# A change to a kernel

A Trainium2 kernel in raw Bass. Each change is traced through the code before it is run; then its result is given, and at the end why.

## The inputs

From the reference program:

~~~python
D_MODEL = 1024
BATCH = 1
SEQ = 512
DEPTH = 1
HEAD_DIM = 64
N_HEADS_A = 4
N_HEADS_C = 4
N_HEADS_D = 4
CONV_CH = 4 * HEAD_DIM
CONV_K = 3
MIX_WIDTH = (N_HEADS_A + N_HEADS_C + N_HEADS_D) * HEAD_DIM + CONV_CH
N_GROUPS = MIX_WIDTH // HEAD_DIM
BLOCK = 128
CMP_LEN = 32
CMP_STRIDE = 16
CMP_HIDDEN = 256
SEL_BLOCK = 64
N_SELECT = 16
NSA_WINDOW = 512
N_NSA_BRANCH = 3
DILATED_CONFIGS = ((128, 1), (512, 4), (2048, 16))
D_FF = -(-(8 * D_MODEL) // (3 * 256)) * 256
A_COLS = N_HEADS_A * HEAD_DIM + 6 * HEAD_DIM + N_NSA_BRANCH * N_HEADS_A
IN_COLS = A_COLS + 3 * CONV_CH + 3 * N_HEADS_C * HEAD_DIM + 3 * N_HEADS_D * HEAD_DIM
NEG_INF = -1e30
FORCE_SCORE = 1e6
RMS_EPS = 1e-6
DEPTH_2 = 4
N_MIXERS = 4
N_A = (DEPTH_2 + 3) // 4
N_B = (DEPTH_2 + 2) // 4
N_C = (DEPTH_2 + 1) // 4
N_D = DEPTH_2 // 4
A_HEADS = 4
A_DV = D_MODEL // A_HEADS
A_DK = A_DV // 2
A_CHUNK = 64
A_IN = 2 * A_HEADS * A_DK + 2 * A_HEADS * A_DV + 2 * A_HEADS
B_HEAD_DIM = 64
B_WINDOW = 128
def setup_inputs(seed=0):
    out = dict(first_inputs(seed))
    for name, value in second_inputs(seed + 1).items():
        if name != "x":
            out[name + "_2"] = value
    return out
def setup_inputs(seed=0):
    import zlib
    import numpy as np
    out = dict(_drawn_inputs(seed))
    spreads = {}
    factors = {'g_q_nsa': 8.0,
     'g_k_cmp': 8.0,
     'g_k_slc': 8.0,
     'g_k_win': 8.0,
     'pe_k_cmp': 6.171,
     'g_q_dil': 8.0,
     'g_k_dil': 6.82,
     'g_out': 3.294,
     'g_ffn': 4.542,
     'ada_b_2': 5.364,
     'mlstm_norm_2': 64.0,
     'swa_sinks_2': 8.0,
     'hgrn_lower_bounds_2': 5.836,
     'hgrn_norm_2': 8.0,
     'diff_norm_2': 31.824}
    for name, (base, spread) in spreads.items():
        noise = np.random.default_rng([zlib.crc32(name.encode()), seed]).standard_normal(out[name].shape)
        drawn = base * np.exp(spread * noise) if base else spread * noise
        out[name] = jnp.asarray(drawn.astype(out[name].dtype))
    for name, factor in factors.items():
        out[name] = (out[name] * factor).astype(out[name].dtype)
    return out
~~~

## The kernel

This version passes the check below. Parts that the changes do not touch are left out, as marked.

~~~python
from collections import namedtuple
from contextlib import ExitStack, contextmanager
import numpy as np
import concourse.bass as bass
import concourse.mybir as mybir
F32 = mybir.dt.float32
F32R = mybir.dt.float32r
I32 = mybir.dt.int32
ACT = mybir.ActivationFunctionType
ALU = mybir.AluOpType
AX_X = mybir.AxisListType.X
P = 128
S = 512
D = 1024
DT = D // P
HD = 64
FF = 2816
FT = FF // P
TT = S // P
SLOT = 8 * P
RING = 4
LEAD = 4
EARLY = 3
ADA_RING = 2
CMP_LEN, CMP_STRIDE = 32, 16
NCMP = (S - CMP_LEN) // CMP_STRIDE + 1
NSA_HEADS = 4
NEG = -1e30
BIG = 3e38
ALPHA = 8 ** 0.25
LAYERS = 4
PARTS = ["first", 0, 1, 2, 3]
LAM_INIT = [0.8 - 0.6 * float(np.exp(-0.3 * i)) for i in range(LAYERS)]
ROPE_THETA = 500000.0
SCALE = HD ** -0.5
SLOPES = [2.0 ** -(i + 1) for i in range(8)]
SLOPES_A, SLOPES_D = SLOPES[0::2], SLOPES[1::2]
W_IN_COLS = np.cumsum([0, 256, 64, 64, 64, 64, 64, 64, 12, 256, 256, 256, 256, 256, 256, 256, 256, 256])
(C_QA, C_KC, C_VC, C_KS, C_VS, C_KW, C_VW, C_GT, C_CB, C_CC, C_CU,
 C_QC, C_KCC, C_VCC, C_QD, C_KD, C_VD) = (int(v) for v in W_IN_COLS[:-1])
FIRST_TILES = ([C_QA, C_QA + P, C_CB, C_CB + P, C_QC, C_QC + P, C_QD, C_QD + P, C_KC, C_KS, C_KW,
                C_CC, C_CC + P, C_CU, C_CU + P, C_KCC, C_KCC + P, C_KD, C_KD + P])
FIRST_VALUES = [C_VCC, C_VCC + P, C_VD, C_VD + P]
MLSTM_TILES = [c for h in range(4) for c in (h * P, 512 + h * P)]
MLSTM_VALUES = [1024 + j * P for j in range(8)]
SWA_ORDER = [8, 0, 1, 2, 3, 4, 5, 6, 7]
SWA_TILES = [j * P for j in SWA_ORDER]
SWA_VALUES = [9 * P]
HGRN_TILES = [j * P for j in range(16)]
HGRN_VALUES = [2048 + j * P for j in range(8)]
DIFF_ORDER = [*range(8, 16), *range(8)]
DIFF_TILES = [j * P for j in DIFF_ORDER]
DIFF_VALUES = [2048 + j * P for j in range(8)]
VALUES_AND_BLOCKS = "bbvbbbvbbbvv"
TILE_ORDER = {1: SWA_ORDER, 3: DIFF_ORDER}
ROPE_PARTNER = [*range(8, 16), *range(8), *range(16, 32)]
IN_PROJ = {"first": (FIRST_TILES, FIRST_VALUES), 0: (MLSTM_TILES, MLSTM_VALUES), 1: (SWA_TILES, SWA_VALUES),
# ... lines 58 to 64 stand in the diff
    counted = {}
    for step in HG_STEPS:
        for hd, lv in step:
            if lv in levels:
                counted[hd, lv] = len(counted) + 1
    return counted
def hg_tiles(level):
    apart = max(HG_WIDTH[level], 32) if level > 5 else 0
# ... lines 73 to 81 stand in the diff
NORM_SUMS = {"first": 7, 0: 2, 3: 0}
NORM_COLS = {"in": 2 * TT, "first": 2 * TT, 0: TT, 2: TT, 3: TT}
NORM_EARLY = {"in": 4, "first": 7, 0: 3, 2: 6, 3: 6}
NORM_SPREAD = {"first": (2, 4), 0: (4, 5), 2: (4, 5), 3: (4, 5)}
COLS = {}
def _columns():
    at = 0
    for name, width in [("g_mix", 8), ("g_ffn", 8), ("g_out", 8), ("g_q_nsa", 1), ("g_k_slc", 1), ("g_k_win", 1),
                        ("g_k_cmp", 1), ("g_q_dil", 1), ("g_k_dil", 1), ("conv_w", 6), ("pe", 32), ("gate_w", 96),
                        ("b_gate", 12), ("w2", 256), ("ada_b", 192), ("ln_g", 64), ("ln_b", 64),
                        ("mlstm_gw", 64), ("mlstm_b", 2), ("mlstm_norm", 8), ("sinks", 16), ("lower", 32),
                        ("hgrn_norm", 8), ("diff_norm", 1), ("diff_lambda", 256)]:
        COLS[name] = (at, width)
        at += width
    return at
NCOLS = _columns()
KEPT = {"ident": 128, "ones": 128, "block64": 128, "eps6": 1, "tiny": 1, "eps6_32": 1, "eps5": 1}
LAYER_CONST = 1024
BIG_CONST = 3 * S
def constants():
    p, f = np.arange(P)[:, None], np.arange(P)[None, :]
    u = np.arange(S)[None, :]
    ident = (p == f).astype(np.float32)
    kept = np.concatenate([ident, np.ones((P, P)), (p // HD == f // HD) / HD, np.full((P, 1), 1e-6),
                           np.full((P, 1), 1e-19), np.full((P, 1), 32 * 32 * 1e-6), np.full((P, 1), 1e-5)], 1).astype(np.float32)
    dist = p + (S - P) - u
    causal = np.where(dist >= 0, 0.0, NEG)
    mult = (dist <= 128).astype(int) + (dist % 4 == 0) + (dist % 16 == 0)
    logmult = np.where((dist >= 0) & (mult > 0), np.log(np.maximum(mult, 1)) / SCALE, NEG)
    big = np.concatenate([dist, causal, logmult], 1).astype(np.float32)
    layer = np.zeros((5, P, LAYER_CONST), np.float32)
    t = np.arange(TT)[:, None] * P
    dc = (p[:, :, None] + t[None]) - (np.arange(NCMP) * CMP_STRIDE + CMP_LEN - 1)[None, None, :]
    dc = dc.reshape(P, TT * NCMP)
    layer[0, :, 0:124] = dc
    layer[0, :, 124:248] = dc >= 0
    layer[0, :, 248:372] = np.where(dc >= 0, 0.0, NEG)
    layer[0, :, 384:512] = p >= f
    layer[0, :, 512:640] = p < f
    layer[0, :, 640:768] = np.where(p < f, 0.0, NEG)
    layer[0, :, 768:896] = (p % 32 == 16 * (f // HD))
    layer[1, :, 768:896] = layer[4, :, 768:896] = layer[3, :, 896:] = (p % 32 == 0)
    for h in range(4):
        layer[1, h, h * P:(h + 1) * P] = 1.0
    layer[1, :, 512:640] = np.where(p <= f, 0.0, -NEG)
    inv = np.zeros((P, 1), np.float32)
    for b in (0, HD):
        for j in range(16):
            inv[b + j, 0] = np.float32(-1.0 if j < 8 else 1.0) * np.float32(ROPE_THETA) ** np.float32(-(j % 8) * 2.0 / 16)
    band = (P + p) - np.arange(2 * P)[None, :]
    for at in (2, 4):
        layer[at, :, 128:129] = inv
    layer[2, :, 256:512] = np.where((band >= 0) & (band < 128), 0.0, NEG)
    row, late = p % 32, f[:, 0:32]
    layer[3, :, 0:32] = row == late
    for lv in range(1, 6):
        b = 1 << (lv - 1)
        layer[3, :, lv * 32:(lv + 1) * 32] = (row // (2 * b) == late // (2 * b)) & (row % (2 * b) < b) & (late % (2 * b) >= b)
    layer[4, :, 256:768] = causal
    return kept, big, layer
PARTS_SPLIT = 3 * DT + FT
def mix_steps(part):
# ... lines 144 to 166 left out
def stream_length(parts):
    n = 0
    for part in parts:
        tiles, values = IN_PROJ[part]
        n += len(tiles) + len(values) + n_gates(part) + (8 if part == "first" else 0) + DT + 2 * FT + 3 * DT
    return n
def program(nc, xT, wstream, ada, cond, cols, kept, bigc, layerc, pos, yT, parts):
    slots_total = stream_length(parts)
    ctx = ExitStack()
    with ctx:
        base = 16512
        top = [0]
        def place(name, shape, dt, at=None):
# ... lines 180 to 197 left out
        kp = place("kept", [P, sum(KEPT.values())], F32)
# ... lines 199 to 220 left out
        for name, at, more in (("first", s1, h_at + 5 * S), ("late", big + 13312, big + 13312 + 3104)):
# ... lines 222 to 270 left out
        bank = [ctx.enter_context(nc.psum_tensor(f"bank{b}", [P, S], F32)) for b in range(8)]
# ... lines 272 to 316 left out
        names = ["const_loaded", "layer_const_loaded", "pos_loaded", "hi_done", "lo_done", "slot_used", "lin_free", "value_done",
# ... lines 318 to 322 left out
                 "gate_out", "blk_ready", "blk_hi_done", "blk_lo_done", "cmp_raw", "cmp_turned", "cmp_hidden", "cmp_act", "cmp_mm", "cmp_sq",
# ... lines 324 to 334 left out
        def job(q, k, width, bias_ap, values, sink=None, off=0, new_sink=False):
            return dict(q=q, k=k, w=width, bias=bias_ap, v=values, sink=sink, off=off, new_sink=new_sink)
# ... lines 337 to 438 left out
        def _(sp):
# ... lines 440 to 494 left out
            for at, part in enumerate(parts):
                tiles, values = IN_PROJ[part]
# ... lines 497 to 500 left out
                load_slots(len(tiles) + len(values) + n_gates(part))
# ... lines 502 to 513 left out
        def _(pool):
# ... lines 515 to 527 left out
            def hgrn():
                pool.wait_ge(sm.hg_ready, 1)
                for s, step in enumerate(HG_STEPS):
# ... lines 531 to 539 left out
                    if s in HG_LOW:
                        low(n["slot"])
                        n.add(slot=1)
            def input_low(tile, scaled, chunks=range(DT)):
                for c in chunks:
# ... lines 545 to 578 left out
            for at, part in enumerate(parts):
                tiles, values = IN_PROJ[part]
                inputs = len(tiles) + len(values) + n_gates(part) + (8 if part == "first" else 0)
# ... lines 582 to 613 left out
                if part == 2:
                    low_to(first_slot + len(tiles) + len(values) + LEAD)
# ... lines 616 to 624 left out
        def _(pe):
# ... lines 626 to 636 left out
            def m_tile(k, mt, i, step, mt_step, hi, lo, chunks, parts_from=None):
# ... lines 638 to 640 left out
                for s, m in enumerate(chunks):
                    if parts_from is not None:
                        pe.wait_ge(sm.part_lo, parts_from + c0 + m)
                    slot_products(k + s, i, step,
                                  [(bank[mt % 4][:, 0:hi.shape[2]], c, hi[:, c0 + c, :], lo[:, c0 + c, :])
                                   for c in range(m)], s == 0, s == len(chunks) - 1)
# ... lines 647 to 652 left out
            def linear(tiles, hi, lo, chunks, after_second=None):
                k, mt, per = n["slot"], n["mt"], len(chunks)
                done = 0
                if mt < 4:
                    for q in range(4):
                        m_tile(k + q * per, mt + q, 0, 0, 0, hi, lo, chunks)
# ... lines 659 to 662 left out
                if count:
                    with loop(pe, count) as i:
                        for q in range(4):
                            m_tile(k + (done + q) * per, mt + done + q, i, 4 * per, 4, hi, lo, chunks)
                for q in range(done + 4 * count, tiles):
                    m_tile(k + q * per, mt + q, 0, 0, 0, hi, lo, chunks)
# ... lines 669 to 732 left out
            def residual_tiles(done, hi, lo, chunks, sums, parts_from=None):
                k, mt, per = n["slot"], n["mt"], len(chunks)
                summed = 0
                for q in range(done, DT + 1):
                    if q < DT:
                        m_tile(k + (q - done) * per, mt + q - done, 0, 0, 0, hi, lo, chunks,
# ... lines 739 to 1019 left out
            def stick_breaking():
# ... lines 1021 to 1036 left out
                def values(hd):
                    e, b = hd % 2, HD * (hd % 2)
                    wait(pe, sm.st_out, hd - 1)
                    pe.wait_ge(sm.st_attn, hd + 1)
                    for j in range(TT):
                        op = mm(bank[6 + e][b:b + HD, j * P:S], first_v[:, j, hd * HD:(hd + 1) * HD],
                                st_z[e][:, SO[j]:SO[j] + CW[j]], start=j == 0, stop=j == TT - 1)
                    op.then_inc(sm.st_pv, 1)
# ... lines 1045 to 1052 left out
                values(0)
                scores(3)
                values(1)
                suffixes(2)
                suffixes(3)
                values(2)
                values(3)
# ... lines 1060 to 1067 left out
            def gate_piece(g, out, chunks):
                k = n["slot"] + g
                if chunks[0] == 0:
                    wait(pe, sm.gate_kept, n["gate"] + g)
                    pe.wait_ge(sm.lo_done, k + 1)
                r = k % RING
                for c in chunks:
                    mm(out, w_hi[r][:, c, :], h_hi[:, c, :], start=c == 0, stop=False)
                    mm(out, w_hi[r][:, c, :], h_lo[:, c, :], start=False, stop=False)
                    op = mm(out, w_lo[r][:, c, :], h_hi[:, c, :], start=False, stop=c == DT - 1)
                if chunks[-1] == DT - 1:
                    op.then_inc(sm.slot_used, 1)
# ... lines 1080 to 1083 left out
                        for at, row in ((0, 4), (16, 6)):
                            op = turn(bank[4][:, at + 4 * t:at + 4 * t + 4], ml_r[0:4, row, t * P:(t + 1) * P],
                                      ident[0:4, 0:4])
                    op.then_inc(sm.ml_turn, 1)
            score_at = [bank[1][:, 0:512], bank[3][:, 0:384], bank[4][:, 0:256], bank[3][:, 384:512]]
            def mlstm():
                items = out_norms(0)
                pe.wait_ge(sm.ml_w, 1)
                def scores(hd):
                    q, k = proj[:, 2 * hd, :], proj[:, 2 * hd + 1, :]
                    wait(pe, sm.ml_a, hd)
                    mm(bank[0][:, :], lc[0:4, hd * P:(hd + 1) * P], ml_r[0:4, 5, :], start=True, stop=True)
                    for j in range(TT):
                        op = mm(score_at[j], k[:, j * P:(j + 1) * P], q[:, j * P:S], start=True, stop=True)
                    op.then_inc(sm.ml_spread, 1)
                scores(0)
                for g in range(2):
                    gate_piece(g, bank[5][:, :], range(DT))
                for hd in range(4):
                    a = ml_a[hd % 2]
                    if hd < 3:
                        scores(hd + 1)
                    pe.wait_ge(sm.ml_a, hd + 1)
                    if hd == 3:
                        pe.wait_ge(sm.ml_ms, 1)
                    for t in range(TT):
                        for j in range(t + 1):
                            at = CO[j] + (t - j) * P
                            op = mm(ml_den[:, 4 * hd + t:4 * hd + t + 1], a[:, at:at + P], one, start=j == 0, stop=j == t)
                    op.then_inc(sm.ml_den, 1)
                    if hd == 3:
                        pe.wait_ge(sm.gate_kept, n["gate"] + 8)
                        for t in range(2):
                            out_spread(0, items, t)
                    wait(pe, sm.ml_out, 2 * hd)
                    for e in range(2):
                        for j in range(TT):
                            op = mm(bank[6 + e][:, j * P:S], ml_v[:, j, hd * 256 + e * P:hd * 256 + (e + 1) * P],
                                    a[:, CO[j]:CO[j] + CW[j]], start=j == 0, stop=j == TT - 1)
                        op.then_inc(sm.ml_num, 1)
                    if hd < 3:
                        gate_piece(2 * hd + 2, bank[5][:, :], range(DT))
                        if hd == 2:
                            pe.wait_ge(sm.ml_dd, 1)
                        group_sum(0, items, hd)
                        gate_piece(2 * hd + 3, bank[5][:, :], range(DT))
                n.add(slot=8, gate=8)
            def hgrn():
                def values(hd):
                    pe.wait_ge(sm.hg_unpacked, hd + 1)
                    pe.wait_ge(sm.hg_diag, HG_DIAG[hd, 7])
                    pe.wait_ge(sm.hg_wide, 2 * hd + 2)
                    wait(pe, sm.hg_out, hd - 1)
                    wait(pe, sm.g_kept, hd - 1)
                    for j in range(TT):
                        op = mm(bank[6 + hd % 2][:, j * P:S], hg_v[:, j, hd * P:(hd + 1) * P],
                                hg_p[hd % 2][:, j, 0:CW[j]], start=j == 0, stop=j == TT - 1)
                    op.then_inc(sm.hg_pv, 1)
                items = out_norms(2)
                pe.wait_ge(sm.hg_ready, 1)
                for s, step in enumerate(HG_STEPS):
                    if s - 1 in HG_SQUARE:
# ... lines 1146 to 1157 stand in the diff
                        if lv >= 2:
                            pe.wait_ge(sm.hg_early, HG_K[hd, lv])
                        if lv == 9:
                            wait(pe, sm.hg_wide, 2 * hd)
                            for j in range(2):
                                op = mm(bank[2][:, j * 256:(j + 1) * 256], kk[:, j * P:(j + 1) * P], qq[:, 256:S],
                                        start=True, stop=True)
                        elif lv == 8:
                            wait(pe, sm.hg_wide, 2 * hd - 1)
                            for j in (0, 2):
                                op = mm(bank[0][:, j * 64:j * 64 + P], kk[:, j * P:(j + 1) * P],
                                        qq[:, (j + 1) * P:(j + 2) * P], start=True, stop=True)
                        else:
                            m = HG_SLOT[hd, lv]
                            if m > 3:
                                user = HG_USER[m - 3]
                                if user in HG_PUT:
                                    pe.wait_ge(sm.hg_put, HG_PUT[user])
                                else:
                                    pe.wait_ge(sm.hg_diag, HG_DIAG[user])
                            for early, late, width in hg_tiles(lv):
                                row, at = early % P, late if lv > 5 else early // P * 32
                                op = mm(bank[3 + m % 3][row:row + width, at:at + width], kk[:, early:early + width],
                                        qq[:, late:late + width], start=True, stop=True)
                        op.then_inc(sm.hg_mm, 1)
                n.add(slot=8, gate=8)
                values(7)
                for t in range(2):
                    out_spread(2, items, t)
            def ffn(sums):
                early_tiles()
                linear(2 * FT - EARLY, h_hi, h_lo, [8])
                residual_tiles(0, hid_hi, hid_lo, [8, 8, 6], sums, parts_from=n["part"])
                n.add(part=FT)
            pe.wait_ge(sm.const_loaded, 48)
            for at, part in enumerate(parts):
                tiles, values = IN_PROJ[part]
                n.add(lc=2 if part == "first" else 1)
                if part == "first":
                    first_tile()
                    first_gates()
                    root_spread()
                    turn(bank[7][:, 0:P], rt[0][:, 0:P], ident).then_inc(sm.rms_turned, 1)
                    linear(len(tiles) - 1, h_hi, h_lo, [8], gate_turns)
                else:
                    early_tiles()
                    if part == 0:
                        mlstm_gates()
                    linear(len(tiles) - EARLY, h_hi, h_lo, [8])
                if part == "first":
                    first_values()
                else:
                    value_tiles(len(values), mlstm_rows if part == 0 else None)
                pe.wait_ge(sm.layer_const_loaded, 16 * n["lc"])
                pe.wait_ge(sm.lin_free, n["mt"])
                if part == "first":
                    first_mixer()
                elif part == 0:
                    mlstm()
                elif part == 1:
                    idle_products(6, 2)
                    pe.wait_ge(sm.mix_ready, n["mix"] + 1)
                    attention(swa_units(), AT["late"], side=(6,), dense=6)
# ... lines 1221 to 1237 left out
        def _(act):
# ... lines 1239 to 1407 left out
            def first_projections():
# ... lines 1409 to 1411 left out
                fn(gates, gates, ACT.Sigmoid).then_inc(sm.gate_out, 1)
# ... lines 1413 to 1471 left out
                        group_squares("first", items, step // 2)
                    elif step == 14:
                        act.wait_ge(sm.att_out, 3 * TT)
                        group_squares("first", items, 6)
                    elif step == 17:
                        group_root("first", items, 0)
                attention(dil_units(), AT["first"], between)
            def rope_tables():
                n.add(rt=1)
                for f in range(2):
                    act.wait_ge(sm.rope_ang, 2 * n["rt"] - 1 + f)
                    fn(rope_cs[:, 1 - f, :], rope_cs[:, 1 - f, :], ACT.Sin).then_inc(sm.rope_ready, 1)
            def gate_evicted(g, at, out, function):
                act.wait_ge(sm.slot_used, n["slot"] + 1)
                fn(at, out, function).then_inc(sm.gate_kept, 1)
                split_ahead(1)
            def mlstm_gates():
                split_ahead(8)
                act.wait_ge(sm.ml_pre, 1)
                link(fn(ml_r[0:4, 2, :], ml_r[0:4, 1, :], ACT.Abs))
                link(fn(ml_r[0:4, 2, :], ml_r[0:4, 2, :], ACT.Exp, scale=-1.0))
                fn(ml_r[0:4, 2, :], ml_r[0:4, 2, :], ACT.Ln, bias=1.0).then_inc(sm.ml_log, 1)
                split_ahead(2)
                act.wait_ge(sm.ml_pre, 2)
                fn(ml_r[0:4, 6, :], ml_r[0:4, 2, :], ACT.Exp, scale=-1.0).then_inc(sm.ml_rows, 1)
                split_ahead(4)
                split_ahead(2)
            def mlstm():
                items = out_norms(0)
                act.wait_ge(sm.ml_w, 1)
                for hd in range(4):
                    act.wait_ge(sm.ml_diag, hd + 1)
                    for j in range(TT - 1):
                        fn(ml_e[:, CO[j] + P:CO[j] + CW[j]], bank[0][:, (j + 1) * P:S], ACT.Exp, scale=-1.0,
                           bias=ml_w[:, 4 * j + hd:4 * j + hd + 1])
                    for j in range(TT):
                        op = fn(ml_e[:, CO[j]:CO[j] + P], ml_d[:, j * P:(j + 1) * P], ACT.Exp, scale=-1.0,
                                bias=ml_w[:, 4 * j + hd:4 * j + hd + 1])
                    op.then_inc(sm.ml_exp, 1)
                    if hd:
                        act.wait_ge(sm.ml_out, 2 * hd)
                        group_squares(0, items, hd - 1)
                    gate_evicted(2 * hd, proj[:, 8 + 2 * hd, :], bank[5][:, :], ACT.Sigmoid)
                    gate_evicted(2 * hd + 1, proj[:, 9 + 2 * hd, :], bank[5][:, :], ACT.Sigmoid)
                n.add(gate=8)
                group_root(0, items, 0)
            def hgrn_gates():
                mt = n["mt"]
                split_ahead(8)
                act.wait_ge(sm.hg_lb, 1)
                fn(lb_w[:, 0:32], lb_w[:, 0:32], ACT.Exp).then_inc(sm.hg_lbe, 1)
                split_ahead(6)
                for h0 in (0, 4):
                    for hd in range(h0, h0 + 4):
                        act.wait_ge(sm.lin_free, mt + 9 + hd)
                        fn(hg_k[:, hd, :], proj[:, 8 + hd, :], ACT.Sigmoid, scale=-1.0)
                        fn(proj[:, 8 + hd, :], proj[:, 8 + hd, :], ACT.Sigmoid).then_inc(sm.hg_sig, 1)
                    split_ahead(2)
                split_ahead(6)
            def hgrn():
                def gate_out(g):
                    act.wait_ge(sm.hg_late, HG_Q[g, 2])
                    act.wait_ge(sm.hg_early, HG_K[g, 2])
# ... lines 1535 to 1542 stand in the diff
                            act.wait_ge(sm.hg_late, HG_Q[hd + 1, 3])
                            act.wait_ge(sm.hg_early, HG_K[hd + 1, 3])
                        act.wait_ge(sm.hg_out, hd + 1)
                        group_squares(2, items, hd)
                    for hd, lv in step:
                        weights = hg_p[hd % 2]
                        if lv in (6, 7):
                            level = bank[3 + HG_SLOT[hd, lv] % 3][:, :].rearrange("p (t q) -> p t q", t=TT)
                            act.wait_ge(sm.hg_mm, HG_MM[hd, lv])
                            if lv == 6:
                                wait(act, sm.hg_pv, hd - 1)
                                fn(weights[0:32, :, 32:64], level[0:32, :, 32:64], ACT.Copy)
                                fn(weights[64:96, :, 96:128], level[64:96, :, 96:128], ACT.Copy).then_inc(sm.hg_diag, 1)
                                act.wait_ge(sm.hg_put, HG_PUT[hd, 5])
                                for row in range(0, P, 32):
                                    op = fn(weights[row:row + 32, :, row:row + 32], hg_w[hd % 2][row:row + 32, :, :], ACT.Copy)
                                op.then_inc(sm.hg_unpacked, 1)
                            else:
                                fn(weights[0:64, :, 64:128], level[0:64, :, 64:128], ACT.Copy).then_inc(sm.hg_diag, 1)
                        elif lv == 8:
                            act.wait_ge(sm.hg_mm, HG_MM[hd, lv])
                            fn(weights[:, 0, 128:256], bank[0][:, 0:128], ACT.Copy)
                            fn(weights[:, 2, 128:256], bank[0][:, 128:256], ACT.Copy).then_inc(sm.hg_wide, 1)
                        elif lv == 9:
                            act.wait_ge(sm.hg_mm, HG_MM[hd, lv])
                            fn(weights[:, 0, 256:512], bank[2][:, 0:256], ACT.Copy)
                            fn(weights[:, 1, 128:384], bank[2][:, 256:512], ACT.Copy).then_inc(sm.hg_wide, 1)
                gate_out(7)
                n.add(gate=8)
                group_root(2, items, 0)
            def ffn():
                k, mt, m0, p0 = n["slot"], n["mt"], n["m"], n["part"]
                def up(q, i):
                    wait(act, sm.part_lo, p0 + q - 1 + 4 * i)
                    act.wait_ge(sm.slot_used, k + 2 * q + 1 + 8 * i)
                    fn(sil[q % 2], bank[(mt + 2 * q) % 4][:, :], ACT.Silu).then_inc(sm.sil_done, 1)
                    split(k + 2 * q + LEAD, i, 8)
                    split(k + 2 * q + 1 + LEAD, i, 8)
                    act.wait_ge(sm.lin_free, mt + 2 * q + 2 + 8 * i)
                    act.wait_ge(sm.const_loaded, 48)
                    fn(hid_hi[:, q + 4 * i, :], sil[q % 2], ACT.Copy).then_inc(sm.part_hi, 1)
                with act.Fori(0, 5) as i:
                    for q in range(4):
                        up(q, i)
                for q in range(20, 22):
                    up(q, 0)
                n.add(slot=2 * FT, mt=2 * FT, part=FT)
            sil = [lc[:, r * S:(r + 1) * S] for r in range(2)]
            act.wait_ge(sm.const_loaded, 48)
            def first_input():
                def square(c):
                    wait(act, sm.n_sum, c - 1)
                    fn(sq[c % 2][:, :], x[:, c, :], ACT.Square).then_inc(sm.n_sq, 1)
                def scaled_high(c):
                    fn(h_hi[:, c, :], x[:, c, :], ACT.Identity, scale=col("g_mix", c)).then_inc(sm.part_hi, 1)
                for squares, slot, highs in (((0, 1), None, (0, 1)), ((2, 3), 0, (2,)), ((4,), None, (3,)), ((), 1, (4,)),
                                             ((5,), None, (5, 6, 7)), ((), 2, ()), ((6, 7), 3, ())):
                    for c in squares:
                        square(c)
                    if slot == 3:
                        fn(act_spare, ones[:, 0:1], ACT.Sqrt)
                    if slot is not None:
                        split(slot)
                    for c in highs:
                        scaled_high(c)
                n.add(sq=DT, part=DT)
                act.wait_ge(sm.n_sum, DT)
                fn(rt[0][:, 0:P], bank[6][:, 0:P], ACT.Sqrt, bias=eps6_32, scale=32 * 32 / D).then_inc(sm.n_root, 1)
            for at, part in enumerate(parts):
                tiles, values = IN_PROJ[part]
                n.add(lc=2 if part == "first" else 1)
                if part == "first":
                    first_input()
                if part == "first":
                    cond_silu()
                if part == "first":
                    first_projections()
                elif part == 0:
                    mlstm_gates()
                elif part == 2:
                    hgrn_gates()
                elif part == 3:
                    split_ahead(12)
                    act.wait_ge(sm.lam_in, 1)
                    fn(lam_w[:, 2:4], lam_w[:, 0:2], ACT.Exp).then_inc(sm.lam_exp, 1)
                    split_ahead(len(tiles) + len(values) - 12)
                else:
                    split_ahead(len(tiles) + len(values))
                n.add(mt=len(tiles) + len(values))
                if part in ("first", 1):
                    fn(act_spare, ones[:, 0:1], ACT.Exp)
                act.wait_ge(sm.lin_free, n["mt"])
                act.wait_ge(sm.layer_const_loaded, 16 * n["lc"])
                if part == "first":
# ... lines 1637 to 1683 left out
        def _(dve):
# ... lines 1685 to 1766 left out
            def keep(tiles, values, between=lambda t: None, order=None, row=None):
# ... lines 1768 to 1775 left out
                if len(values) == 1:
                    v.tensor_copy(swa_v.rearrange("p t g d -> p (t g d)"), tile_done(1)[:, :]).then_inc(sm.lin_free, 1)
                else:
                    for t, out in enumerate(values):
# ... lines 1780 to 1995 left out
            def first_values():
# ... lines 1997 to 2014 left out
                dve.wait_ge(sm.gate_out, 1)
# ... lines 2016 to 2043 left out
            def stick_breaking():
# ... lines 2045 to 2060 left out
                def output(hd):
                    dve.wait_ge(sm.st_pv, hd + 1)
                    b = HD * (hd % 2)
                    v.tensor_copy(half(4 + hd // 2, hd), bank[6 + hd % 2][b:b + HD, :]).then_inc(sm.st_out, 1)
# ... lines 2065 to 2070 left out
                output(0)
                scaled(2)
                keep(2)
                output(1)
# ... lines 2075 to 2078 left out
                output(2)
                output(3)
# ... lines 2081 to 2142 left out
            def mlstm():
# ... lines 2144 to 2156 left out
                def output(hd):
                    for e in range(2):
                        dve.wait_ge(sm.ml_num, 2 * hd + e + 1)
                        v.tensor_copy(proj[:, 2 * hd + e, :], bank[6 + e][:, :]).then_inc(sm.ml_out, 1)
# ... lines 2161 to 2176 left out
                def before(t):
                    if t == 1:
                        sizes(1)
                        output(3)
# ... lines 2181 to 2185 left out
                for hd in range(3):
                    diagonal(hd + 1)
                    output(hd)
# ... lines 2189 to 2201 left out
                                    col("lower", 0, 32).rearrange("p (l c) -> p l c", l=4),
                                    top.unsqueeze(1).to_broadcast([P, 4, 8]), ALU.subtract).then_inc(sm.hg_lb, 1)
                elif t == 12:
                    dve.wait_ge(sm.hg_lbe, 1)
                    link(v.tensor_reduce(top, e.rearrange("p (l c) -> p c l", l=4), AX_X, ALU.add))
                    v.tensor_tensor(lb, e[:, 8:16], e[:, 16:24], ALU.add)
                    v.tensor_tensor(one_lb, e[:, 0:8], e[:, 24:32], ALU.add)
                    link(v.reciprocal(top, top))
                    v.tensor_tensor(lb, lb, top, ALU.mult)
                    link(v.tensor_tensor(one_lb, one_lb, top, ALU.mult))
                elif t == 15:
                    for hd in range(8):
                        f = proj[:, 8 + hd, :]
                        dve.wait_ge(sm.hg_sig, hd + 1)
                        v.tensor_scalar(hg_k[:, hd, :], hg_k[:, hd, :], one_lb[:, hd:hd + 1], None, ALU.mult)
                        op = v.tensor_scalar(f, f, one_lb[:, hd:hd + 1], lb[:, hd:hd + 1], ALU.mult, ALU.add)
                    link(op)
                    for b in (2, 4, 8, 16):
                        pairs = hg_pow[b // 2].rearrange("p (n h) -> p n h", h=2)
                        link(v.tensor_tensor(hg_pow[b], pairs[:, :, 0], pairs[:, :, 1], ALU.mult))
                elif t == 19:
                    for weights in hg_p:
                        for j in range(TT):
                            v.memset(weights[:, j, 0:P], 0.0)
                    for packed in hg_w:
                        v.memset(packed[:, :, :], 0.0)
                    for b in (32, 64, 128):
                        pairs = hg_pow[b // 2].rearrange("p (n h) -> p n h", h=2)
                        op = v.tensor_tensor(hg_pow[b], pairs[:, :, 0], pairs[:, :, 1], ALU.mult)
                        if b < 128:
                            link(op)
                    op.then_inc(sm.hg_ready, 1)
                    dve.wait_ge(sm.hg_ready, 1)
            def hgrn():
                def late_update(hd, lv):
                    if lv == 0:
                        return
                    wait(dve, sm.hg_mm, HG_MM[hd, lv - 1])
                    if lv == 1:
                        late, factor = proj[:, hd, :], proj[:, 8 + hd, :]
                    else:
                        b = HG_WIDTH[lv - 1]
                        late, factor = halves(proj[:, hd, :], b)[1], hg_factor(hd, b, 0)
                        if lv == 9:
                            late, factor = late[:, 1:2, :], factor[:, 1:2, :]
                    v.tensor_tensor(late, late, factor, ALU.mult).then_inc(sm.hg_late, 1)
                def put(hd, lv):
                    if lv >= 6:
                        return
                    dve.wait_ge(sm.hg_mm, HG_MM[hd, lv])
                    wait(dve, sm.hg_put, HG_PUT[hd, lv] - 1)
                    if lv == 0:
                        wait(dve, sm.hg_unpacked, hd - 1)
                    mask = lc[:, lv * 32:(lv + 1) * 32]
                    v.copy_predicated(hg_w[hd % 2][:, :, :],
                                      mask.bitcast(I32).unsqueeze(1).to_broadcast([P, TT, 32]),
                                      bank[3 + HG_SLOT[hd, lv] % 3][:, 0:P].rearrange("p (t q) -> p t q", t=TT)
                                      ).then_inc(sm.hg_put, 1)
                def keep_sum(hd):
                    dve.wait_ge(sm.g_sum, n["gsum"] + hd + 1)
                    v.tensor_copy(norm_columns(2, hd, hd + 1), norm_sums(2, hd, hd + 1)).then_inc(sm.g_kept, 1)
                def output(hd):
# ... lines 2264 to 2276 stand in the diff
                keep_sum(6)
                group_inverse(2, items, 0)
                output(7)
                n.add(slot=8)
                group_norm(items, 0, NORM_SPREAD[2])
                group_norms(2, items, lambda t: keep_sum(7) if t == 3 else None)
            def lambdas():
                a = col("diff_lambda", 0, 256).rearrange("p (l d) -> p l d", l=4)
                prod = small[:, 0:128].rearrange("p (l d) -> p l d", l=2)
                link(v.tensor_tensor(prod, a[:, 0:4:2, :], a[:, 1:4:2, :], ALU.mult))
                v.tensor_reduce(lam_w[:, 0:2], prod, AX_X, ALU.add).then_inc(sm.lam_in, 1)
                v.tensor_scalar(lam_w[:, 5:6], col("diff_norm"), 1.0 - LAM_INIT[3], None, ALU.mult)
            def lambda_out():
                dve.wait_ge(sm.lam_exp, 1)
                link(v.tensor_tensor(lam, lam_w[:, 3:4], lam_w[:, 2:3], ALU.subtract))
                link(v.tensor_scalar(lam, lam, -LAM_INIT[3], None, ALU.add))
            def ffn(ahead, layer):
                k, mt, p0, s0, a0, cg = n["slot"], n["mt"], n["part"], n["sil"], n["ada"], n["cg"]
                def ada_slot(a, kc, i):
                    dve.wait_ge(ada_loaded[a % ADA_RING], 16 * (a // ADA_RING + 1) + 64 * i)
                    w = ada_raw[a % ADA_RING][:, :]
                    v.tensor_tensor_reduce(w, w, cond_row[:, :], 1.0, 0.0, ALU.mult, ALU.add,
                                           ada_part[:, kc:kc + 1]).then_inc(sm.ada_used, 1)
                def ada_out(g, i):
                    dve.wait_ge(sm.ada_used, a0 + 8 * g + 8 + 8 * i)
                    v.tensor_tensor(mod[ahead % 2][:, bass.ds(8 * g + 8 * i, 8)], ada_part[:, :],
                                    co[:, bass.ds(COLS["ada_b"][0] + 48 * ahead + 8 * g + 8 * i, 8)],
                                    ALU.add).then_inc(sm.ada_mod, 1)
                    dve.wait_ge(sm.ada_mod, cg + g + 1 + i)
                def up(q, i):
                    dve.wait_ge(sm.sil_done, s0 + q + 1 + 4 * i)
                    dve.wait_ge(sm.slot_used, k + 2 * q + 2 + 8 * i)
                    v.tensor_tensor(sil[q % 2], bank[(mt + 2 * q + 1) % 4][:, :], sil[q % 2],
                                    ALU.mult).then_inc(sm.lin_free, 2)
                    dve.wait_ge(sm.part_hi, p0 + q + 1 + 4 * i)
                    v.tensor_tensor(hid_lo[:, q + 4 * i, :], sil[q % 2], hid_hi[:, q + 4 * i, :].bitcast(F32),
                                    ALU.subtract).then_inc(sm.part_lo, 1)
                if ahead is not None:
                    n.add(cond=1)
                    dve.wait_ge(sm.cond_done, n["cond"])
                with dve.Fori(0, 5) as i:
                    for q in range(4):
                        if ahead is not None:
                            ada_slot(a0 + 2 * q, 2 * q, i)
                            ada_slot(a0 + 2 * q + 1, 2 * q + 1, i)
                        up(q, i)
                    if ahead is not None:
                        ada_out(0, i)
                for q in range(20, 22):
                    if ahead is not None:
                        for kc in range(4 * (q - 20), 4 * (q - 20) + 4):
                            ada_slot(a0 + 40 + kc, kc, 0)
                    up(q, 0)
                if ahead is not None:
                    ada_out(5, 0)
                    n.add(ada=48, cg=6)
                    dve.wait_ge(sm.ada_mod, n["cg"])
                    more = mod[ahead % 2][:, :].rearrange("p (s k) -> p s k", s=2)[:, :, 8:24]
                    link(v.tensor_scalar(more, more, 1.0, None, ALU.add))
                n.add(slot=2 * FT, mt=2 * FT, part=FT, sil=FT)
            sil = [lc[:, r * S:(r + 1) * S] for r in range(2)]
            dve.wait_ge(sm.const_loaded, 48)
# ... lines 2339 to 2346 left out
            for at, part in enumerate(parts):
                tiles, values = IN_PROJ[part]
# ... lines 2349 to 2409 left out
def weight_stream(a, parts):
    out = []
    every = [j * P for j in range(DT)]
    for part in parts:
# ... lines 2414 to 2420 left out
        tiles, values = IN_PROJ[part]
        out += slot_rows(w_in, tiles)
        kinds = {"v": slot_rows(w_in, values) if len(values) < TT else []}
        if len(values) >= TT:
            for g in range(0, len(values), TT):
                w = np.concatenate([w_in[:, c:c + P] for c in values[g:g + TT]], 1)
# ... lines 2427 to 2491 left out
~~~

## The check

Each version is built for the chip and then run in the instruction-level simulator with its race detector on. The run must end, and the outputs must be finite and agree with the reference within bounds. A version can fail by a data race, a semaphore race, a deadlock, NaN or inf, wrong values, a read of memory that it has not written, or a refusal by the build. The simulator fills memory that was never written with NaN and refuses most reads of bytes that still belong to an earlier tile.

## Change 1, to the kernel above

~~~diff
--- before.py
+++ after.py
@@ -58,7 +58,7 @@
            2: (HGRN_TILES, HGRN_VALUES), 3: (DIFF_TILES, DIFF_VALUES)}
 GATE_TILES = {0: [2048 + j * P for j in range(8)], 2: [3072 + j * P for j in range(8)]}
 HG_WIDTH = [0, 1, 2, 4, 8, 16, 32, 64, 128, 256]
-HG_APART = 5
+HG_APART = 4
 HG_STEPS = [[(hd, s - HG_APART * hd) for hd in range(8) if 0 <= s - HG_APART * hd < len(HG_WIDTH)]
             for s in range(HG_APART * 7 + len(HG_WIDTH))]
 def hg_count(levels):
@@ -73,9 +73,10 @@
     width = apart or 32
     return [(at, at + apart, width) for at in range(0, S, 2 * width if apart else width)]
 HG_GATE_AT = [HG_APART * (g + g // 4) + 1 for g in range(8)]
-HG_GATE = {HG_GATE_AT[g] + q: (g, (2 * q, 2 * q + 1)) for g in range(8) for q in range(4)}
-HG_LOW = [HG_GATE_AT[g] + 6 for g in range(7)]
-HG_SQUARE = {HG_APART * (hd + 2) + 3: hd for hd in range(7)}
+HG_GATE = {HG_GATE_AT[g] + q: (g, tuple(range(3 * q, min(3 * q + 3, DT)))) for g in range(8) for q in range(3)}
+HG_LOW = [HG_GATE_AT[g] + 5 for g in range(7)]
+HG_VALUES = {HG_APART * hd + 11: hd for hd in range(7)}
+HG_SQUARE = {s + 1: hd for s, hd in HG_VALUES.items()}
 HG_MM, HG_Q, HG_K, HG_SLOT = (hg_count(levels) for levels in (range(10), range(1, 10), range(2, 10), range(8)))
 HG_PUT, HG_DIAG = hg_count(range(6)), hg_count((6, 7))
 HG_USER = {m: which for which, m in HG_SLOT.items()}
@@ -1146,12 +1147,15 @@
                         group_sum(2, items, HG_SQUARE[s - 1])
                     g, chunks = HG_GATE.get(s, (0, ()))
                     if chunks:
-                        gate_piece(g, bank[1][:, :], chunks[0:1])
-                    if s % HG_APART == 0 and s >= 2 * HG_APART:
-                        values(s // HG_APART - 2)
+                        gate_piece(g, bank[1][:, :], chunks[0:1] if len(step) > 1 else chunks)
+                    if s in HG_VALUES:
+                        values(HG_VALUES[s])
                     for place_of, (hd, lv) in enumerate(step):
-                        if chunks and place_of == len(step) - 1:
-                            gate_piece(g, bank[1][:, :], chunks[1:2])
+                        if place_of:
+                            rest = chunks[1:] if place_of == len(step) - 1 else chunks[1:2]
+                            chunks = chunks[:1] + chunks[1 + len(rest):]
+                            if rest:
+                                gate_piece(g, bank[1][:, :], rest)
                         kk, qq = hg_k[:, hd, :], proj[:, hd, :]
                         if lv >= 1:
                             pe.wait_ge(sm.hg_late, HG_Q[hd, lv])
@@ -1535,8 +1539,8 @@
                     gate_evicted(g, hg_gate_at[g], bank[1][:, :], ACT.Silu)
                 items = out_norms(2)
                 for s, step in enumerate(HG_STEPS):
-                    if s - 4 in HG_GATE_AT:
-                        gate_out(HG_GATE_AT.index(s - 4))
+                    if s - 3 in HG_GATE_AT:
+                        gate_out(HG_GATE_AT.index(s - 3))
                     if s in HG_SQUARE:
                         hd = HG_SQUARE[s]
                         if hd in (0, 2):
@@ -2264,13 +2268,13 @@
                     dve.wait_ge(sm.hg_pv, hd + 1)
                     v.tensor_copy(proj[:, hd, :], bank[6 + hd % 2][:, :]).then_inc(sm.hg_out, 1)
                 for s, step in enumerate(HG_STEPS):
-                    for at in range(2):
+                    for at in range(3):
                         if at < len(step):
                             late_update(*step[at])
                         if s and at < len(HG_STEPS[s - 1]):
                             put(*HG_STEPS[s - 1][at])
-                    if s % HG_APART == 1 and s > 2 * HG_APART:
-                        output(s // HG_APART - 2)
+                    if s - 1 in HG_VALUES:
+                        output(HG_VALUES[s - 1])
                     if s - 2 in HG_SQUARE:
                         keep_sum(HG_SQUARE[s - 2])
                 items = out_norms(2)
~~~

### Trace

1. Hunks in order.
 - `HG_APART` 5→4: respaces `HG_STEPS`, hence all counters `HG_MM`, `HG_Q`, `HG_K`, `HG_SLOT`, `HG_PUT`, `HG_DIAG`.
 - `HG_GATE` goes from 4 to 3 steps per gate; `HG_LOW` at+5; new `HG_VALUES`; `HG_SQUARE` derived from it.
 - PE `hgrn`: gate pieces into bank 1 split over up to three items; `values` (banks 6, 7) placed by `HG_VALUES`.
 - ACT `hgrn`: `gate_out` moves from step at+4 to at+3 (`slot_used`, `gate_kept`).
 - DVE `hgrn`: `range(3)` for updates and puts; `output` placed by `HG_VALUES`.

2. Step tables. `range(HG_APART * 7 + len(HG_WIDTH))` is range(38), so s runs 0..37. Step 8 holds (0,8),(1,4),(2,0); step 9 holds (0,9),(1,5),(2,1); step 10 holds (1,6),(2,2); step 11 holds (1,7),(2,3). At most three items share a step. `HG_GATE_AT` = 1, 5, 9, 13, 21, 25, 29, 33. `HG_VALUES` has keys 11, 15, ..., 35, and `HG_SQUARE` has 12, ..., 36.

3. Gate pieces on PE. Does every chunk run exactly once? Gate 0 takes step 1 chunks (0,1,2), step 2 (3,4,5) and step 3 (6,7). Those steps have one item each, so `chunks[0:1] if len(step) > 1 else chunks` issues them all and no `place_of` exceeds 0. With two items (step 5), chunk 0 goes first, then at place 1 `rest = chunks[1:]`. With three items (step 9, chunks 0,1,2), place 1 issues chunk 1, `chunks` becomes (0,2), and place 2 issues chunk 2. Step 33 holds (6,9),(7,5), step 34 (7,6), step 35 (7,7): complete too. Two chunks over two items give one each. Chunk order stays 0..7, so start, stop and the `slot_used` increment hold.

4. DVE with three items: are updates and puts still issued in the order counted? Step 9 issues late(0,9); late(1,5), put(1,4); late(2,1), put(2,0). Both `HG_Q` and `HG_PUT` count in step order, and this issue order matches. `late_update` waits `HG_MM[hd, lv - 1]`, which belongs to the preceding step, so DVE never waits for a PE matmul of its own step.

5. PSUM slots in banks 3 to 5. Each steady step has two items below level 8. At step 9, (2,1) reuses the bank of (1,4) and PE waits `HG_PUT[user]`; DVE does that put before late(2,1), which PE also needs. At step 11, (2,3) reuses the bank of (1,6), covered by `HG_DIAG[user]`. No cycle here.

6. Double buffers with three heads in flight. `hg_w[hd % 2]`: put(2,0) at DVE step 9 waits `hg_unpacked` 1, raised by ACT at step 6. `hg_p[hd % 2]`: ACT level 6 of head 2 at step 14 waits `hg_pv` 1, and values(0) is at PE step 11. The writes to head 0's weights finish with (0,9) at step 9, and `values` waits `hg_wide` 2. Waits, not spacing, order these buffers.

7. Output and sums. values(0) at PE 11, output(0) at DVE 12, squares at ACT 12, `group_sum` at PE 13, `keep_sum` at DVE 14. For head 6: 35, 36, 36, 37, and 38 would be outside the loop, matching the retained `keep_sum(6)` after it. values(7) waits `hg_out` 6 and `g_kept` 6, the latter given at DVE step 34. Those tails agree.

8. ACT tail: does `gate_out` have the same boundary? The loop now has `if s - 3 in HG_GATE_AT:` / `gate_out(HG_GATE_AT.index(s - 3))`. Gates 0..7 give s = 4, 8, 12, 16, 24, 28, 32, 36. The last, 36, is inside 0..37, so `gate_out(7)` runs in the loop. Before, gate 7 was at 5·8+1 = 41 and 41+4 = 45 lay outside range(45), so the loop handled gates 0..6 only.

9. After the loop the unchanged lines read `gate_out(7)`, `n.add(gate=8)`, `group_root(2, items, 0)`. Gate 7 is therefore evicted twice, making nine `gate_evicted` calls for eight gates. What does the ninth wait for? `act.wait_ge(sm.slot_used, n["slot"] + 1)` carries no g, and `split_ahead(1)` follows each eviction. The body of `split_ahead` is left out, but consecutive gates in `mlstm` use the same text, and `hgrn` adds only gate=8 at the end. For these waits to name successive gates, `split_ahead` must advance `n["slot"]`.

10. On that reading, the first eight calls wait for the eight gate slots and the ninth waits for the next `slot_used`. PE raises gate increments eight times here, then `n.add(slot=8, gate=8)`, values(7) and `out_spread(2, items, t)`. The next slot is the first output-projection weight tile, used in a stage whose call is left out.

11. Could PE reach that slot without ACT? Its operands are the normalised mixer output. DVE makes them by `keep_sum(6)`, `group_inverse(2, items, 0)`, `group_norm`. The inverse needs the root, and `group_root(2, items, 0)` stands on ACT after the second `gate_out(7)`. ScalarE's queue is strict FIFO, as the Trainium skill's PSUM page says, so the root cannot pass the blocked wait. ACT waits for PE's ninth slot, PE for DVE's normalised input, DVE for ACT's root: a cycle.

12. Remaining places. Gate reuse of bank 1: `wait(pe, sm.gate_kept, n["gate"] + g)` at PE step at+4 follows ACT's eviction at at+3. Pool `HG_LOW` at+5 follows the ACT split at at+3. `gate_out` waits `HG_Q[g, 2]`, reached at step 4g+2, before its own step. None closes a loop inside the 38 steps.

13. Weighing. Steps 3 to 7 are consistent. The duplicated `gate_out(7)` is certain on every schedule. The omitted helper bodies leave some doubt about its exact form, but an extra eviction whose slot wait precedes the root points to a hang at the end of the HGRN mixer. The forecast is a deadlock.

Verdict before the run: it deadlocks (chance of passing: 4 in 100).

### Result

The version deadlocked.

~~~text
DeadlockException: Deadlock detected!
simulate(): machine quiescent with 42 timeline(s) still parked — deadlock:
  core 0 I-11228: parked on SemWait { wait: SyncWait { sync_type: semaphore, id: 140, ant_name: Some("g_inv"), wait_mode: sem_ge_imm, wait_value: Some(7), wait_reg: None }, receive_overhead_ns: 29 }
  core 0 I-1305: parked on SemWait { wait: SyncWait { sync_type: semaphore, id: 104, ant_name: Some("lo_done"), wait_mode: sem_ge_imm, wait_value: Some(330), wait_reg: None }, receive_overhead_ns: 0 }
  core 0 I-16966: parked on SemWait { wait: SyncWait { sync_type: semaphore, id: 105, ant_name: Some("slot_used"), wait_mode: sem_ge_imm, wait_value: Some(326), wait_reg: None }, receive_overhead_ns: 8 }
[cut]
~~~

## Trying a fix

Steps 8 to 11 name the fault, the second `gate_out(7)`. The printed stream terms put 325 slots before the output projection if `first` has no gates, so `slot_used` 326 is likely the ninth eviction's wait, and `g_inv` 7 is starved behind it. The repair supplies exactly eight evictions.

~~~diff
--- before.py
+++ after.py
@@ -1572,5 +1572,4 @@
                             fn(weights[:, 0, 256:512], bank[2][:, 0:256], ACT.Copy)
                             fn(weights[:, 1, 128:384], bank[2][:, 256:512], ACT.Copy).then_inc(sm.hg_wide, 1)
-                gate_out(7)
                 n.add(gate=8)
                 group_root(2, items, 0)
~~~

Gate 7 is evicted once, at step 36, after its last chunk at PE step 35. ACT then reaches `group_root` with eight evictions and eight slot splits, so DVE can form the inverse. `HG_SQUARE` and `keep_sum(6)` already agree at the tail. The remaining risk is the unprinted Pool loop, which must take three items per step, and buffers behind left-out helpers. Neither shows a sign in the message, so passing is likely. Chance of passing: 87 in 100.

The patched version passed the check.

The pass confirms that eight evictions suffice and that the hang hid no second fault that the check can find; it settles nothing about the chip. The patch cures the fault and keeps the whole respacing, with no order added. The body of `n_gates` is left out: the count of 325 took eight gate slots each for parts 0 and 2 from `GATE_TILES` and assumed none for `first` and part 1, and the reading of `g_inv` rested on left-out lines. The forecast's doubts, the Pool loop and the left-out helpers, brought no failure in the simulator.

## Why change 1 failed

The rule is one eviction for each gate slot, and it comes from the code's counting: each call of `gate_evicted` consumes one `slot_used` count, and PE gives eight here. Before the change the tail call was the eighth, because gate 7's delayed step, 45, lay outside range(45). On a chip (not run) the same waits would hang, ScalarE's queue being strict FIFO on the Trainium skill's PSUM page.

The trace in hindsight. The forecast was right, for the real cause. Step 8 decided it, with step 9 turning the repeat into nine evictions for eight gates. Steps 9 and 10 rested on the left-out `split_ahead`; the printed 326 supports the reading that it advances `n["slot"]`, if `first` and part 1 have no gate slots. Step 11 guessed the left-out `group_root` and `group_inverse`; the parked `g_inv` wait supports the cycle, though PE likely stops in `out_spread`, ahead of the projection. The patched version keeps all the respaced steps, so the banks, double buffers and chunk splits of steps 3 to 7 and step 12 hold in the simulator.

To carry over. When a software-pipelined loop is respaced, recompute for each delayed stage whether its last trip now falls inside the loop, and compare that with the hand-written calls after it; here one stage moved inside while its tail call stayed.
